# A change to a kernel

A Trainium2 kernel in raw Bass. Each change is traced through the code before it is run; then its result is given, and at the end why.

## The inputs

From the reference program:

~~~python
D_MODEL = 1024
BATCH = 1
SEQ = 256
DEPTH = 2
DEC_BATCH = 8
DEC_SEQ = 8
PAST_LEN = 2048
PAGE_SIZE = 128
MIX_WIDTH = D_MODEL
A_WIDTH = MIX_WIDTH // 2
B_WIDTH = MIX_WIDTH - A_WIDTH
CHUNK_A = 128
A_HEADS = 4
A_HEAD_DIM = A_WIDTH // A_HEADS
B_EXPAND = 128
B_HEADS = B_WIDTH // B_EXPAND
B_DK = B_EXPAND
B_DV = B_WIDTH // B_HEADS
B_QK = B_HEADS * B_DK
CHUNK_B = 64
IN_COLS = 2 * A_WIDTH + 2 * B_QK + 2 * B_WIDTH
SPLITS = [A_WIDTH, 2 * A_WIDTH, 2 * A_WIDTH + B_QK, 2 * A_WIDTH + 2 * B_QK, 2 * A_WIDTH + 2 * B_QK + B_WIDTH]
D_FF = 2816
N_EXPERTS = 8
TOP_K = 2
N_DENSE = (DEPTH + 1) // 2
N_MOE = DEPTH // 2
ALPHA = (2.0 * DEPTH) ** 0.25
BETA = (8.0 * DEPTH) ** -0.25
LN_EPS = 1e-5
RMS_EPS = 1e-6
kernel_name = "hymba_gmlp_hgrn2_deepnorm_adaln_moe_step"
_drawn_inputs = setup_inputs
def setup_inputs(seed: int = 0) -> dict:
    key = jax.random.key(seed)
    ks = jax.random.split(key, 32)
    def nrm(k, shape, scale):
        return jax.random.normal(k, shape, jnp.float32) * scale
    d = D_MODEL
    gate_offset = jnp.concatenate([jnp.zeros((2 * d,), jnp.float32), jnp.ones((d,), jnp.float32),
                                   jnp.zeros((2 * d,), jnp.float32), jnp.ones((d,), jnp.float32)])
    return {
        'x_prompt': nrm(ks[0], (BATCH, SEQ, d), 1.0),
        'x_sample': nrm(ks[1], (DEC_BATCH, DEC_SEQ, d), 1.0),
        'state_hgrn': nrm(ks[2], (DEPTH, DEC_BATCH, B_HEADS, B_DK, B_DV), 0.5),
        'c_prompt': nrm(ks[3], (BATCH, d), 1.0),
        'c_sample': nrm(ks[4], (DEC_BATCH, d), 1.0),
        'w_ada': nrm(ks[5], (DEPTH, d, 6 * d), 0.2 * d ** -0.5),
        'b_ada': nrm(ks[6], (DEPTH, 6 * d), 0.02) + gate_offset,
        'w_in': nrm(ks[7], (DEPTH, d, IN_COLS), d ** -0.5),
        'w_out': nrm(ks[8], (DEPTH, MIX_WIDTH, d), BETA * MIX_WIDTH ** -0.5),
        'a_ln_w': 1.0 + nrm(ks[9], (DEPTH, A_WIDTH), 0.02),
        'a_ln_b': nrm(ks[10], (DEPTH, A_WIDTH), 0.02),
        'a_ws': nrm(ks[11], (DEPTH, A_HEADS, CHUNK_A, CHUNK_A), CHUNK_A ** -0.5),
        'a_bs': 1.0 + nrm(ks[12], (DEPTH, A_HEADS, CHUNK_A), 0.02),
        'lb_logits': nrm(ks[13], (DEPTH, B_QK), 0.5),
        'b_norm_w': 1.0 + nrm(ks[14], (DEPTH, B_DV), 0.02),
        'ln1_w': 1.0 + nrm(ks[15], (DEPTH, d), 0.02),
        'ln1_b': nrm(ks[16], (DEPTH, d), 0.02),
        'ln2_w': 1.0 + nrm(ks[17], (DEPTH, d), 0.02),
        'ln2_b': nrm(ks[18], (DEPTH, d), 0.02),
        'w_ff_gate': nrm(ks[19], (N_DENSE, d, D_FF), d ** -0.5),
        'w_ff_up': nrm(ks[20], (N_DENSE, d, D_FF), d ** -0.5),
        'w_ff_down': nrm(ks[21], (N_DENSE, D_FF, d), BETA * D_FF ** -0.5),
        'w_router': nrm(ks[22], (N_MOE, d, N_EXPERTS), d ** -0.5),
        'e_gate': nrm(ks[23], (N_MOE, N_EXPERTS, d, D_FF), d ** -0.5),
        'e_up': nrm(ks[24], (N_MOE, N_EXPERTS, d, D_FF), d ** -0.5),
        'e_down': nrm(ks[25], (N_MOE, N_EXPERTS, D_FF, d), BETA * D_FF ** -0.5),
    }
def setup_inputs(seed=0):
    import zlib
    import numpy as np
    out = dict(_drawn_inputs(seed))
    spreads = {}
    factors = {'a_ln_w': 8.018, 'a_ln_b': 8.204, 'a_bs': 4.836, 'b_norm_w': 6.038}
    for name, (base, spread) in spreads.items():
        noise = np.random.default_rng([zlib.crc32(name.encode()), seed]).standard_normal(out[name].shape)
        drawn = base * np.exp(spread * noise) if base else spread * noise
        out[name] = __import__('jax').numpy.asarray(drawn.astype(out[name].dtype))
    for name, factor in factors.items():
        out[name] = (out[name] * factor).astype(out[name].dtype)
    return out
~~~

## The kernel

This version passes the check below. Parts that the changes do not touch are left out, as marked.

~~~python
from contextlib import ExitStack
import concourse.bass as bass
from concourse import mybir
ALU = mybir.AluOpType
ACT = mybir.ActivationFunctionType
AX = mybir.AxisListType
F32 = mybir.dt.float32
F32R = mybir.dt.float32r
I32 = mybir.dt.int32
P = 128
class Signal:
    def __init__(self, sem, per=1, base=0):
        self.sem, self.per, self.base = sem, per, base
    def at(self, turn, i=0):
        return turn * self.per + (self.base + i + 1)
def hybrid_trunk(nc, x_prompt, x_sample, state_hgrn, c_prompt, c_sample, w_ada, b_ada, w_in, w_out,
# ... lines 17 to 19 left out
    D = x_prompt.shape[2]
    TP = x_prompt.shape[1]
    NB, DS = x_sample.shape[0], x_sample.shape[1]
    TS = NB * DS
    T = TP + TS
    DEPTH = w_ada.shape[0]
    KD = D // P
# ... lines 27 to 29 left out
    DFF = w_ff_gate.shape[2]
    ALPHA = (2.0 * DEPTH) ** 0.25
    LN_EPS, RMS_EPS = 1e-5, 1e-6
    NM = 6 * KD
    NC = 1 + NB
# ... lines 35 to 40 left out
    CW = 256
    SLOT = KD * CW
    NFC = DFF // CW
# ... lines 44 to 48 left out
    NADA = 6 * D // CW
# ... lines 50 to 79 left out
    NALL = DEPTH * NADA
# ... lines 81 to 87 left out
    LATE = 6
    NEARLY = NALL - 2 * LATE
# ... lines 90 to 121 left out
    with ExitStack() as ctx:
        def sb(name, shape, dt=F32, c=ctx):
            return c.enter_context(nc.sbuf_tensor(name, shape, dt))
        def signal(name, per=1, base=0):
            return Signal(ctx.enter_context(nc.semaphore(name)), per, base)
# ... lines 127 to 129 left out
        xT = sb("xT", [P, KD, T])
        ident = sb("ident", [P, P])
        ones = sb("ones", [P, P])
        col_iota = sb("col_iota", [P, P])
        rep8 = sb("rep8", [DS, TS])
        same_seq = sb("same_seq", [TS, TS])
# ... lines 136 to 142 stand in the diff
        lbv = sb("lbv", [P, DEPTH, 2, H])
        lnA = sb("lnA", [P, DEPTH, 4 * KD])
# ... lines 145 to 148 left out
        nmean = wide[:, 0:T]
# ... lines 150 to 157 left out
        with ExitStack() as c1:
# ... lines 159 to 166 left out
            S = sb("S", [P, H, T], c=c1)
# ... lines 168 to 186 left out
            ms, rs = vmv, vstat
        with ExitStack() as c2:
# ... lines 189 to 191 left out
            with ExitStack() as cx:
                sb("lnx_pad", [P, (NT * NE * P - 4 * T)], c=cx)
                lnx = sb("lnx", [P, 4, T], c=cx)
# ... lines 195 to 207 left out
            before = sb("before", [P, P], c=c2)
# ... lines 209 to 219 left out
        with ExitStack() as c3:
            xtok = sb("xtok", [P, NT, D], c=c3)
            crow = sb("crow", [NC, D], c=c3)
# ... lines 223 to 225 left out
        with ExitStack() as c5:
            xg0 = [sb("xg0_hi", [P, KD, 2 * P], F32R, c=c5), sb("xg0_lo", [P, KD, 2 * P], F32R, c=c5)]
            aT_hi = sb("aT_hi", [P, 4, P], F32R, c=c5)
            aT_lo = sb("aT_lo", [P, 4, P], F32R, c=c5)
            GT = sb("GT", [P, T], F32R, c=c5)
        xg_hi, xg_lo = ([a[i] for a in (xg0, xg1)] for i in range(2))
        bank = [ctx.enter_context(nc.psum_tensor(f"bank{i}", [P, 512], F32)) for i in range(8)]
        rows_in = signal("rows_in")
        crow_in = signal("crow_in")
        x_in = signal("x_in")
        prep_in = signal("prep_in")
        consts = signal("consts")
# ... lines 238 to 305 left out
        sh_mm = signal("sh_mm", 2)
        sh_ready = signal("sh_ready", 2)
# ... lines 308 to 319 stand in the diff
        g_mm = signal("g_mm", 2)
        g_read = signal("g_read", 2)
# ... lines 322 to 366 left out
        f_rs = signal("f_rs")
# ... lines 368 to 373 stand in the diff
        def chunk_source(kind, l, c):
            if kind == "ada":
# ... lines 376 to 385 left out
        def slot_as(slot, kind):
            if kind == "down":
                return slot.rearrange("p (j n) -> p j n", n=D)
            return slot.rearrange("p (k n) -> p k n", n=2 * CW if kind == "ada" else CW)
# ... lines 390 to 451 left out
        def _(pool):
            count = [0]
            def link(ins):
                count[0] += 1
                ins.then_inc(pool_link.sem, 1)
                pool.wait_ge(pool_link.sem, count[0])
# ... lines 458 to 479 left out
            link(pool.affine_select(out=in_seq[:], in_=ones[0:TS, 0:NB], compare_op=ALU.is_ge, fill=0.0, base=0,
# ... lines 481 to 483 left out
            link(pool.tensor_tensor(in_half[:], in_seq[:, 0:NB // 2], in_seq[:, NB // 2:NB], ALU.add))
# ... lines 485 to 487 left out
            link(pool.affine_select(out=lower_e[:], in_=ones[:, 0:NE * NE].rearrange("p (i j) -> p i j", j=NE),
# ... lines 489 to 500 stand in the diff
                                       ALU.subtract).then_inc(less_mean.sem, 1)
            for l in range(DEPTH):
# ... lines 503 to 519 left out
                if l == 0:
                    pool.wait_ge(ada_used.sem, NEARLY)
# ... lines 522 to 557 left out
            for i, n in enumerate(POOL_OUT):
# ... lines 559 to 562 left out
                pool.tensor_tensor(xtok[0:nt, t, cols], xtok[0:nt, t, cols], ln_rows[0:nt, 1, cols], ALU.add).then_inc(out_done[n].sem, 1)
# ... lines 564 to 585 left out
        def ada_wide(p):
            return wide[:] if p < NEARLY // 2 else accT[:].rearrange("p k t -> p (k t)")[:, 0:2 * CW]
# ... lines 588 to 595 left out
        def sum_banks(i):
            return (bank[1], bank[2]) if i else (bank[7], bank[6])
        @block.tensor
        def _(pe):
            def split_mm(out, xh, xl, wh, wl, start, stop, w_moves=False):
# ... lines 601 to 603 left out
                    return pe.matmul(out, xl, wh, start=False, stop=stop)
                pe.matmul(out, wh, xh, start=start, stop=False)
# ... lines 606 to 612 stand in the diff
                if half == 0 and before_it:
                    pe.wait_ge(ada_sum.sem, before_it[-1] + 1)
# ... lines 615 to 627 stand in the diff
                pe.wait_ge(ada_row.sem, p + 1)
                for m in range(4):
                    last = pe.transpose(bank[ada_bank(p)][:, m * P:(m + 1) * P], ada_wide(p)[:, m * P:(m + 1) * P], ident[:])
                last.then_inc(ada_T.sem, 1)
                adas[0] += 1
            def ada_group(l, w, m):
                for i in group_ada.get((w, m), []) if l == 0 else []:
                    ada(i)
# ... lines 636 to 643 left out
            def win_first(l):
                parts_ = [(split_chunk(("win", l, WIN_ORDER[w])), w, m) for w in range(2) for m in range(2)]
                for kk in range(KD):
                    if kk % 2 == 0:
                        pe.wait_ge(h_lo.sem, h_lo.at(l, kk // 2))
                    for (wh, wl), w, m in parts_:
                        cols = slice(m * P, (m + 1) * P)
                        last = split_mm(bank[1 + 2 * w + m][:, 0:T], act_hi[:, kk, :], act_lo[:, kk, :],
                                        wh[:, kk, cols], wl[:, kk, cols], kk == 0, kk == KD - 1)
# ... lines 653 to 658 stand in the diff
                n_proj[0] += 4
            def win(l, w):
                wh, wl = split_chunk(("win", l, WIN_ORDER[w]))
                tok = WIN_ORDER[w] // 2 in (1, 4)
                for m in range(NT if tok else 2):
                    pe.wait_ge(proj_read.sem, n_proj[0] - 1)
                    b = proj_bank(n_proj[0])
                    for kk in range(KD):
# ... lines 667 to 670 left out
                        else:
                            cols = slice(m * P, (m + 1) * P)
# ... lines 673 to 677 left out
                    if (l, w, m) == (0, NWIN - 1, 0):
                        ada_turn()
# ... lines 680 to 689 left out
                                         start=True, stop=True)
                last.then_inc(lvl_done.sem, 1)
# ... lines 692 to 707 stand in the diff
                    pe.wait_ge(x_in.sem, 16 * 2)
                if n >= 2:
# ... lines 710 to 721 left out
            for i in range(ADA_A):
                ada(i)
# ... lines 724 to 732 left out
            for l in range(DEPTH):
                for w in range(NWIN):
# ... lines 735 to 738 left out
                    if w == 2:
                        pe.wait_ge(prep_in.sem, 16 * 4 * (l + 1))
                        if l:
                            pe.wait_ge(ada_sum.sem, NALL // 2)
# ... lines 743 to 756 left out
                for t, t0, n in VTILES:
# ... lines 758 to 760 left out
                    bias = bsr[:] if t < 2 else bsr[:, :, 0:DS].unsqueeze(2).to_broadcast([1, H, NB, DS])
# ... lines 762 to 844 left out
                shift(l, 0)
                for j in range(2, KD):
# ... lines 847 to 861 stand in the diff
                        if kk % 2 == 0:
                            pe.wait_ge(h_lo.sem, h_lo.at(0, 4 + kk // 2))
                        for n, ((wh, wl), b, done) in enumerate(first):
                            cols = slice(n % 2 * P, (n % 2 + 1) * P)
                            last = split_mm(bank[b][:, 0:T], act_hi[:, kk, :], act_lo[:, kk, :], wh[:, kk, cols], wl[:, kk, cols],
# ... lines 867 to 872 stand in the diff
                        if kind == "down":
                            pe.wait_ge(a_lo.sem, a_lo.at(c))
                            for m in range(KD):
                                i = KD * c + m
                                if KD * (NFC - 2) <= i - 3:
                                    pe.wait_ge(d_read.sem, i - 2 - KD * (NFC - 2))
# ... lines 879 to 883 left out
                                                    j == 0, j == 1)
# ... lines 885 to 892 stand in the diff
                            pe.wait_ge(read.sem, read.at(c - 1, m))
                            for kk in range(KD):
                                last = split_mm(bank[b0 + m][:, 0:T], act_hi[:, kk, :], act_lo[:, kk, :],
# ... lines 896 to 905 stand in the diff
                if i >= 4:
# ... lines 907 to 986 left out
            def turn(rd, e, b):
# ... lines 988 to 1103 left out
        def _(act):
            links = [0]
            def link(ins):
                links[0] += 1
                ins.then_inc(act_link.sem, 1)
                act.wait_ge(act_link.sem, links[0])
            done = [0]
            def make_hi(upto):
                while done[0] <= min(upto, NSPLIT - 1):
# ... lines 1113 to 1116 left out
                    act.activation(w_hi[:, i % SPL, :], slot, ACT.Copy).then_inc(hi_ready.sem, 1)
                    done[0] += 1
            def ada_rows(i):
                p, half = divmod(i, 2)
                if half == 0:
                    return
                act.wait_ge(ada_used.sem, i + 1)
                if p:
                    act.wait_ge(ada_T.sem, p)
                act.activation(ada_wide(p), bank[ada_bank(p)][:, :], ACT.Copy).then_inc(ada_row.sem, 1)
            def squares(l, i, m):
                if m == 0:
                    act.wait_ge(sh_mm.sem, sh_mm.at(l, i))
                    act.activation(lnx[:, 2, :], sum_banks(i)[0][:, 0:T], ACT.Copy, scale=1.0 / P).then_inc(sh_ready.sem, 1)
                    act.activation(warm[:], eps[:, 0:1], ACT.Sqrt)
                act.wait_ge(dev_ready.sem, dev_ready.at(l, KD * i + m))
                if m >= 2:
# ... lines 1134 to 1145 stand in the diff
                act.activation(tok_hi[:, t, 512 * half:512 * half + 512], bank[1 + i % 4][:, :], ACT.Copy).then_inc(h2_hi.sem, 1)
            def modulated(l, i, out):
                sh, sc = 3 * KD * i, 3 * KD * i + KD
                for a in range(4):
                    if (l, i) == (0, 0):
                        act.wait_ge(mod_read.sem, mod_read.at(0, 0))
                    else:
                        act.wait_ge(xn_ready.sem, xn_ready.at(l if i else l - 1, 4 * (1 - i) + a))
# ... lines 1154 to 1158 left out
                    for kk in (2 * a, 2 * a + 1):
                        last = act.activation(out[:, kk, 0:TP], xT[:, kk, 0:TP], ACT.Identity, scale=modT[:, sc + kk, 0:1],
                                              bias=modT[:, sh + kk, 0:1])
                    last.then_inc(hp_ready.sem, 1)
                    if (l, i) != (DEPTH - 1, 1):
                        ks = slice(2 * a, 2 * a + 2)
                        act.wait_ge(hp_ready.sem, hp_ready.at(l, 4 * i + a))
                        act.wait_ge(hs_ready.sem, hs_ready.at(l, 4 * i + a))
                        act.activation(act_hi[:, ks, :], out[:, ks, :], ACT.Copy).then_inc(h_hi.sem, 1)
# ... lines 1168 to 1171 left out
            def expert_hi(rd, first, upto):
                for i in range(first, min(upto, NR - 1) + 1):
# ... lines 1174 to 1177 left out
                    act.activation(w_hi[:, (NSPLIT + i) % SPL, :], raw[:, s, :], ACT.Copy).then_inc(hi_ready.sem, 1)
            act.wait_ge(crow_in.sem, 16 * 2)
            act.activation(crow[:], crow[:], ACT.Silu).then_inc(crow_silu.sem, 1)
            for i in range(6):
                ada_rows(i)
            act.wait_ge(vec_ready.sem, 1)
            act.activation(lt[:, 2:4, :], lt[:, 0:2, :], ACT.Exp).then_inc(lt_exp.sem, 1)
            ada_rows(6)
            ada_rows(7)
            make_hi(0)
            evs = [0]
# ... lines 1189 to 1196 stand in the diff
                    what, half = WIN_ORDER[w] // 2, WIN_ORDER[w] % 2
                    for i in [j for kk in range(KD) for j in group_ada.get((0, kk), [])] if (l, w) == (0, 0) else []:
                        ada_rows(i)
                    for m in range(NT if what in (1, 4) else 2):
# ... lines 1201 to 1203 left out
                        if what in (1, 4):
                            t0, n = TILES[m]
                            dst = (vtok if what == 1 else itok)[0:n, m, half * CW:(half + 1) * CW]
                            src, func = b[0:n, 0:CW], ACT.Gelu if what == 1 else ACT.Copy
# ... lines 1208 to 1213 left out
                        for i in group_ada.get((w, m), []) if l == 0 and w > 1 else []:
                            ada_rows(i)
# ... lines 1216 to 1218 left out
                    if w == 2:
                        act.wait_ge(ws_T.sem, ws_T.at(l, 0))
                        act.activation(wsT[:].rearrange("p h t -> p (h t)"), bank[7][:, :], ACT.Copy).then_inc(ws_read.sem, 1)
# ... lines 1222 to 1232 left out
                    if w == 9:
                        act.wait_ge(v_var.sem, v_var.at(l))
                        act.activation(vmv[:, :, 2], vmv[:, :, 1], ACT.Sqrt, bias=eps[:, 0:1]).then_inc(v_sd.sem, 1)
                act.wait_ge(D_ready.sem, D_ready.at(l, NL - 1))
                act.activation(D_[:], D_[:], ACT.Exp).then_inc(E_ready.sem, 1)
                for t, t0, n in VTILES:
                    act.wait_ge(kd_T.sem, kd_T.at(l, t))
                    act.activation(kd[0:n, t, :], bank[3 + t][0:n, :], ACT.Copy).then_inc(kd_ready.sem, 1)
                act.wait_ge(sp_mm.sem, sp_mm.at(l, 0))
                act.activation(kdsp[:, NT * AW:SLOT], bank[6][:, :], ACT.Copy).then_inc(sp_ready.sem, 1)
                act.wait_ge(mx_read.sem, mx_read.at(l, 2))
                act.activation(act_hi[:, 0:H, :], ug[:, 0:H, :], ACT.Copy).then_inc(mix_hi.sem, 1)
                base = split_index[("wout", l, 0)]
                def squared(t):
                    n = VTILES[t][2]
                    act.wait_ge(*((ot_mm.sem, ot_mm.at(l, t)) if t < 2 else (qs_mm.sem, qs_mm.at(l, H - 1))))
                    act.activation(osq[0:n, t % 2, :], bank[(1, 2, 5)[t]][0:n, :], ACT.Square).then_inc(osq_ready.sem, 1)
                def root(i):
# ... lines 1251 to 1253 left out
                    act.activation(ms[0:n, ts, :], ms[0:n, ts, :], ACT.Sqrt, scale=1.0 / P, bias=eps[0:n, 1:2]).then_inc(osd_ready.sem, 1)
                def mixed(t):
                    _, t0, n = VTILES[t]
                    act.wait_ge(ob_ready.sem, ob_ready.at(l, t))
                    act.activation(act_hi[:, H:2 * H, t0:t0 + n], ug[:, H:2 * H, t0:t0 + n], ACT.Copy).then_inc(mix_hi.sem, 1)
                def keep_state(h):
                    act.wait_ge(qs_mm.sem, qs_mm.at(l, h))
                    for b in range(NB):
                        c0 = TP + (b + 1) * DS - 1
                        last = act.activation(states[h][:, b, :], states[h][:, b, :], ACT.Copy, scale=fe[:, h, c0:c0 + 1])
# ... lines 1264 to 1279 left out
                        if j in (2, 4, 6):
                            keep_state(j // 2)
# ... lines 1282 to 1293 stand in the diff
                    for c in range(NFC):
                        for m in range(2):
# ... lines 1296 to 1299 left out
                        make_hi(at[("up", c + 1)] if c < NFC - 1 else at[("down", c)])
# ... lines 1301 to 1303 left out
                        act.activation(dT_hi[c % 2].rearrange("p j t -> p (j t)"), aa[:, :], ACT.Copy).then_inc(a_hi.sem, 1)
                        make_hi(at[("down", c)])
                    make_hi(at[("down", NFC - 1)] + 2)
# ... lines 1307 to 1314 stand in the diff
            act.activation(spread[:, 0:2, 0:P], ident[:].unsqueeze(1).to_broadcast([P, 2, P]), ACT.Copy)
            act.activation(spread[0:TS, 2, P - TS:P], ident[0:TS, 0:TS], ACT.Copy).then_inc(spread_ready.sem, 1)
# ... lines 1317 to 1321 left out
            def gathered(rd, p, f):
                act.wait_ge(gx_mm.sem, gx_mm.at(rd, NF * p + f))
                act.activation(xg_hi[p % 2][:, 2 * f:2 * f + 2, :].rearrange("p k s -> p (k s)"),
                               bank[gather_bank(p, f)][:, :], ACT.Copy).then_inc(xg_hi_ready.sem, 1)
# ... lines 1326 to 1334 left out
            def turned(rd, e, b):
# ... lines 1336 to 1340 left out
                act.activation(aT_hi[:].rearrange("p j s -> p (j s)")[:, 0:w], bank[7][:, 0:w], ACT.Copy).then_inc(ea_hi.sem, 1)
            def weighted(rd, e):
# ... lines 1343 to 1345 left out
                for half in range(2):
                    act.activation(y_hi[:, 512 * half:512 * half + 512], bank[5 + half][:, :], ACT.Copy,
                                   scale=wslot[:, e:e + 1]).then_inc(yw_hi.sem, 1)
            def experts(rd):
# ... lines 1350 to 1356 left out
                for e in range(NE):
# ... lines 1358 to 1370 left out
                    for b in range(1, NEB):
# ... lines 1372 to 1384 left out
                        if b == 2:
# ... lines 1386 to 1390 left out
                            act.activation(GT[:, TP:T], bank[0][:, 2 * MW + P - TS:2 * MW + P], ACT.Copy).then_inc(GT_read.sem, 1)
# ... lines 1392 to 1405 left out
            act.activation(fmv[:, :, 2], fmv[:, :, 1], ACT.Sqrt, bias=eps[:, 0:1]).then_inc(f_sd.sem, 1)
            act.wait_ge(f_rs.sem, 1)
            for n in POOL_OUT:
# ... lines 1409 to 1412 left out
                act.activation(xtok[0:nt, t, cols], xtok[0:nt, t, cols], ACT.Copy, scale=fmv[0:nt, t, 3:4]).then_inc(f_by_rs.sem, 1)
        @block.vector
        def _(dve):
            links = [0]
            def link(ins):
                links[0] += 1
                ins.then_inc(dve_link.sem, 1)
                dve.wait_ge(dve_link.sem, links[0])
            done = [0]
            def make_lo(upto):
                while done[0] <= min(upto, NSPLIT - 1):
                    i = done[0]
                    dve.wait_ge(hi_ready.sem, i + 1)
                    dve.tensor_tensor(w_lo[:, i % SPL, :], raw_slot(landed["w", i][0]),
                                      w_hi[:, i % SPL, :].bitcast(F32), ALU.subtract).then_inc(lo_ready.sem, 1)
                    done[0] += 1
            def expert_lo(rd, first, upto):
                for i in range(first, min(upto, NR - 1) + 1):
                    s, r = moe_raw(i), (NSPLIT + i) % SPL
                    dve.wait_ge(hi_ready.sem, rd * NR + (NSPLIT + i + 1))
                    dve.tensor_tensor(w_lo[:, r, :], raw[:, s, :], w_hi[:, r, :].bitcast(F32),
                                      ALU.subtract).then_inc(lo_ready.sem, 1)
# ... lines 1435 to 1438 left out
            def center(l, i, m):
                if m == 0:
                    dve.wait_ge(sh_ready.sem, sh_ready.at(l, i))
                dve.wait_ge(z_ready.sem, z_ready.at(l, KD * i + m))
                dve.tensor_tensor(xT[:, m, :], xT[:, m, :], lnx[:, 2, :], ALU.subtract).then_inc(dev_ready.sem, 1)
            def quarter(row, a):
# ... lines 1445 to 1460 stand in the diff
                    dve.wait_ge(less_mean.sem, less_mean.at(l, 3 * i + a - 1))
                dve.tensor_tensor(xT[:, ks, :], xT[:, ks, :], quarter(nmean[:], a), ALU.mult).then_inc(xn_ready.sem, 1)
                dve.wait_ge(xn_ready.sem, xn_ready.at(l, 4 * i + a))
            def modulate(l, i, out):
                sh, sc = 3 * KD * i, 3 * KD * i + KD
                def low(a):
                    ks = slice(2 * a, 2 * a + 2)
                    dve.wait_ge(h_hi.sem, h_hi.at(l, 4 * i + a))
                    dve.tensor_tensor(act_lo[:, ks, :], out[:, ks, :], act_hi[:, ks, :].bitcast(F32),
                                      ALU.subtract).then_inc(h_lo.sem, 1)
# ... lines 1471 to 1474 left out
                for a in range(4):
                    ks = slice(2 * a, 2 * a + 2)
                    if (l, i) != (0, 0):
                        normalise(l if i else l - 1, 1 - i, a)
                    link(dve.tensor_tensor(samples(out[:, ks, TP:T]), samples(xT[:, ks, TP:T]), per_seq(sc + 2 * a, 2), ALU.mult))
                    dve.tensor_tensor(samples(out[:, ks, TP:T]), samples(out[:, ks, TP:T]), per_seq(sh + 2 * a, 2),
                                      ALU.add).then_inc(hs_ready.sem, 1)
# ... lines 1482 to 1498 left out
            def modulation(l, part):
                a, b = (0, 2 * KD) if part == 0 else (2 * KD, NM)
                dve.wait_ge(ada_sum.sem, l * (NADA // 2) + b * P // (2 * CW))
                bias = vecT[:, l, V_ADA + a:V_ADA + b].unsqueeze(2).to_broadcast([P, b - a, NC])
# ... lines 1503 to 1505 left out
                if (l, part) != (0, 0):
# ... lines 1507 to 1509 left out
                    scale, shift = modT[:, sc:sc + KD, :], modT[:, sc - KD:sc, :]
# ... lines 1511 to 1522 left out
            def ada_sums(p):
                c = p % (NADA // 2)
                dve.wait_ge(ada_T.sem, p + 1)
                dve.tensor_reduce(bank[0][:, 4 * NC * c:4 * NC * (c + 1)].rearrange("p (m c) -> p m c", c=NC),
                                  bank[ada_bank(p)][:, :].rearrange("p (m g c) -> p m c g", m=4, g=4)[:, :, 0:NC, :],
                                  AX.X, ALU.add).then_inc(ada_sum.sem, 1)
# ... lines 1529 to 1561 left out
            for l in range(DEPTH):
# ... lines 1563 to 1578 left out
                for w in range(NWIN):
# ... lines 1580 to 1586 left out
                    if w == 2:
# ... lines 1588 to 1592 left out
                        dve.tensor_scalar(k[:], fe[:], -1.0, 1.0, ALU.mult, ALU.add).then_inc(fg_ready.sem, 1)
# ... lines 1594 to 1610 left out
                    if w >= 4 and w - 4 < NL - 1:
# ... lines 1612 to 1619 left out
                        dve.tensor_tensor(d4[:, :, :, hb:2 * hb], b4[:, :, :, hb:2 * hb], mid, ALU.subtract).then_inc(D_ready.sem, 1)
# ... lines 1621 to 1691 left out
                def scaled(t):
                    n = VTILES[t][2]
                    dve.tensor_tensor(vtok[0:n, t, :].rearrange("p (h v) -> p h v", v=P),
                                      bank[(1, 2, 5)[t]][0:n, :].rearrange("p (h v) -> p h v", v=P),
                                      rs[0:n, t, 0:H].unsqueeze(2).to_broadcast([n, H, P]), ALU.mult).then_inc(on_ready.sem, 1)
# ... lines 1697 to 1702 left out
                def low_b(t):
                    _, t0, n = VTILES[t]
                    dve.wait_ge(mix_hi.sem, mix_hi.at(l, 1 + t))
                    dve.tensor_tensor(act_lo[:, H:2 * H, t0:t0 + n], ug[:, H:2 * H, t0:t0 + n],
                                      act_hi[:, H:2 * H, t0:t0 + n].bitcast(F32), ALU.subtract).then_inc(mix_lo.sem, 1)
# ... lines 1708 to 1720 left out
                dve.tensor_tensor(act_lo[:, 0:H, :], ug[:, 0:H, :], act_hi[:, 0:H, :].bitcast(F32),
                                  ALU.subtract).then_inc(mix_lo.sem, 1)
# ... lines 1723 to 1729 left out
                for h in range(H):
                    last = dve.scalar_tensor_tensor(stp[:, h, :], stp[:, h, :], fe[:, h, TP - 1:TP], bank[6][:, h * P:(h + 1) * P],
                                                    ALU.mult, ALU.add)
# ... lines 1733 to 1744 left out
                for m in range(KD):
                    if m:
                        make_lo(min(base + m // 2 + 2, base + NWO + 1 if l == 0 else base + NWO - 1))
                    if m in (3, 5, 7):
# ... lines 1749 to 1761 stand in the diff
                deviation(l, 0)
                modulate(l, 1, hf)
                if l == 0:
                    at = {key: split_index[(key[0], 0, key[1])] for key in FFN_ORDER}
                    def gather_down(c):
                        for m in range(KD):
                            i = KD * c + m
                            dve.wait_ge(d_mm.sem, i + 1)
                            if c < NFC - 2:
                                if c:
                                    dve.wait_ge(d_added.sem, d_added.at(c - 1, m))
                                    ins = dve.tensor_tensor(accT[:, m, :], accT[:, m, :], bank[5 + i % 3][:, 0:T], ALU.add)
# ... lines 1774 to 1778 left out
                            last = add_gated(m, bank[5 + i % 3], 5 * KD, (d_read.sem, d_read.at(c - NFC + 2, m)), (d_read.sem, 1))
# ... lines 1780 to 1785 left out
                    def flush():
                        for m in range(KD):
                            dve.wait_ge(d_added.sem, d_added.at(NFC - 3, m))
# ... lines 1789 to 1800 left out
                    def low_part(c):
                        dve.wait_ge(a_hi.sem, a_hi.at(c))
                        dve.tensor_tensor(dT_lo[c % 2].rearrange("p j t -> p (j t)"), aa[:, :],
                                          dT_hi[c % 2].rearrange("p j t -> p (j t)").bitcast(F32), ALU.subtract).then_inc(a_lo.sem, 1)
# ... lines 1805 to 1827 left out
            def tokens_low(i):
# ... lines 1829 to 1832 left out
                dve.tensor_tensor((tok_hi if t == 2 else tok_lo)[r0:P, t, cols], bank[1 + i % 4][r0:P, :],
                                  tok_hi[r0:P, t, cols].bitcast(F32), ALU.subtract).then_inc(h2_lo.sem, 1)
# ... lines 1835 to 1840 left out
            dve.tensor_tensor(lg[:, 1], lg[:, 0], over_e(0), ALU.subtract).then_inc(rt_sub.sem, 1)
# ... lines 1842 to 1863 left out
            dve.tensor_scalar(cnt[:, 9:10], cnt[:, 8:9], P + 0.5, 1.0, ALU.is_gt, ALU.add).then_inc(sc_read.sem, 1)
            link(dve.tensor_scalar(cnt[:, 10:11], cnt[:, 8:9], 2 * P + 0.5, None, ALU.is_gt))
            dve.tensor_tensor(rounds_i[:], cnt[:, 9:10], cnt[:, 10:11], ALU.add).then_inc(rounds_ready.sem, 1)
# ... lines 1867 to 1880 left out
            dve.tensor_tensor(spread[:, :, P + NE:MW], comb, spread[:, :, P:P + NE].bitcast(F32),
                              ALU.subtract).then_inc(spread_ready.sem, 1)
            def gathered(rd, p, f):
                dve.wait_ge(xg_hi_ready.sem, xg_hi_ready.at(rd, NF * p + f))
                ks = slice(2 * f, 2 * f + 2)
                dve.tensor_tensor(xg_lo[p % 2][:, ks, :].rearrange("p k s -> p (k s)"), bank[gather_bank(p, f)][:, :],
                                  xg_hi[p % 2][:, ks, :].rearrange("p k s -> p (k s)").bitcast(F32),
                                  ALU.subtract).then_inc(xg_lo_ready.sem, 1)
# ... lines 1889 to 1898 left out
            def turned(rd, e, b):
                w = EB[b][1]
                dve.wait_ge(ea_hi.sem, ea_hi.at(rd, NEB * e + b))
                dve.tensor_tensor(aT_lo[:].rearrange("p j s -> p (j s)")[:, 0:w], bank[7][:, 0:w],
                                  aT_hi[:].rearrange("p j s -> p (j s)")[:, 0:w].bitcast(F32), ALU.subtract).then_inc(ea_lo.sem, 1)
            def weighted(rd, e):
                for half in range(2):
                    cols = slice(512 * half, 512 * half + 512)
                    dve.wait_ge(yw_hi.sem, yw_hi.at(rd, 2 * e + half))
                    dve.scalar_tensor_tensor(y_lo[:, cols], bank[5 + half][:, :], wslot[:, e:e + 1], y_hi[:, cols].bitcast(F32),
                                             ALU.mult, ALU.subtract).then_inc(yw_lo.sem, 1)
            def scattered(rd, e, m):
# ... lines 1911 to 1914 left out
                elif e:
                    dve.wait_ge(sc_read.sem, sc_read.at(rd, KD * (e - 1) + m))
                    dve.tensor_tensor(accT[:, m, :], accT[:, m, :], b[:, 0:T], ALU.add).then_inc(sc_read.sem, 1)
# ... lines 1918 to 2061 left out
~~~

## The check

Each version is built for the chip and then run in the instruction-level simulator with its race detector on. The run must end, and the outputs must be finite and agree with the reference within bounds. A version can fail by a data race, a semaphore race, a deadlock, NaN or inf, wrong values, a read of memory that it has not written, or a refusal by the build. The simulator fills memory that was never written with NaN and refuses most reads of bytes that still belong to an earlier tile.

## Change 1, to the kernel above

~~~diff
--- before.py
+++ after.py
@@ -136,7 +136,7 @@
         in_seq = sb("in_seq", [TS, NB])
         in_half = sb("in_half", [TS, NB // 2])
         lower_e = sb("lower_e", [P, NE, NE])
-        eps = sb("eps", [P, 2])
+        eps = sb("eps", [P, 3])
         cT = sb("cT", [P, KD, 32])
         NV = NM + 4 * KD + H + 1
         vecT = sb("vecT", [P, DEPTH, NV])
@@ -308,12 +308,10 @@
         dev_ready = signal("dev_ready", 2 * KD)
         sq_ready = signal("sq_ready", 2 * KD)
         sq_used = signal("sq_used", 2 * KD)
-        sum_mm = signal("sum_mm", 2)
-        md_ready = signal("md_ready", 2)
+        stat_mm = signal("stat_mm", 2 * 3)
+        stat_act = signal("stat_act", 2 * 5)
+        stat_dve = signal("stat_dve", 2 * 2)
         less_mean = signal("less_mean", 2 * 3)
-        msq_ready = signal("msq_ready", 2)
-        var_ready = signal("var_ready", 2)
-        sd_ready = signal("sd_ready", 2)
         xn_ready = signal("xn_ready", 8)
         y_ready = signal("y_ready")
         x_ready = signal("x_ready", 2)
@@ -368,6 +366,11 @@
         f_by_rs = signal("f_by_rs")
         out_done = [signal(f"out_done{i}") for i in range(2 * NT)]
         outs = signal("outs")
+        TQ = T // 4
+        LN_SUM = 1.0 / (32.0 * D)
+        QUARTER_SUMS, MEAN_SUMS, ROOT_ROWS = range(3)
+        SUMS_COPIED, MEAN_SQUARED, MEAN_COPIED, ROOTED, ROOT_COPIED = range(5)
+        VARIANCE, INVERSE = range(2)
         block = ctx.enter_context(nc.Block())
         def tiled(ap):
             return ap.rearrange("(k p) n -> p k n", p=P)
@@ -489,12 +492,13 @@
                                     compare_op=ALU.is_ge, fill=0.0, base=-1, pattern=[[1, NE], [-1, NE]],
                                     channel_multiplier=0))
             link(pool.memset(eps[:, 0:1], LN_EPS))
+            link(pool.memset(eps[:, 2:3], 32.0 * 32.0 * LN_EPS))
             pool.memset(eps[:, 1:2], RMS_EPS).then_inc(consts.sem, 1)
             def minus_mean(l, i):
-                pool.wait_ge(md_ready.sem, md_ready.at(l, i))
+                pool.wait_ge(stat_act.sem, stat_act.at(l, 5 * i + MEAN_COPIED))
                 pool.wait_ge(sq_ready.sem, sq_ready.at(l, KD * i + KD - 1))
                 pool.wait_ge(dev_ready.sem, dev_ready.at(l, KD * i + KD - 1))
-                pool.wait_ge(sum_mm.sem, sum_mm.at(l, i))
+                pool.wait_ge(sq_used.sem, sq_used.at(l, KD * i + KD - 1))
                 for a in range(1, 4):
                     ks = slice(2 * a, 2 * a + 2)
                     pool.tensor_tensor(xT[:, ks, :], xT[:, ks, :], lnx[:, 3, :].unsqueeze(1).to_broadcast([P, 2, T]),
@@ -606,7 +610,7 @@
                 pe.matmul(out, wh, xl, start=False, stop=False)
                 return pe.matmul(out, wl, xh, start=False, stop=stop)
             adas = [0]
-            def ada(i):
+            def ada(i, turn=True):
                 w = slot_as(loaded(pe, ("ada", i)), "ada")
                 p, half = divmod(i, 2)
                 before_it = [j for j in range(p) if ada_bank(j) == ada_bank(p)]
@@ -615,13 +619,13 @@
                 if half == 0 and p == FREE_7 + 1 - FREE_7 % 2:
                     pe.wait_ge(ws_read.sem, ws_read.at(0, 1))
                 if half == 0 and p == NEARLY // 2 + 1:
-                    pe.wait_ge(var_ready.sem, var_ready.at(0, 0))
+                    pe.wait_ge(xn_ready.sem, xn_ready.at(0, 0))
                 b = bank[ada_bank(p)]
                 for g in range(4):
                     last = pe.matmul(b[32 * g:32 * g + 32, :], cT[:, 4 * half + g, :], w[:, g, :],
                                      start=(half == 0), stop=(half == 1))
                 last.then_inc(ada_used.sem, 1)
-                if half == 0 and p - adas[0] == 1:
+                if turn and half == 0 and p - adas[0] == 1:
                     ada_turn()
             def ada_turn():
                 p = adas[0]
@@ -653,6 +657,8 @@
                         if kk == KD - 1:
                             last.then_inc(proj.sem, 1)
                     ada_group(l, 0, kk)
+                    if l and kk in (5, 7):
+                        ada_turn()
                 ada_group(l, 1, 0)
                 if l:
                     ada_turn()
@@ -692,16 +698,35 @@
             def shift(l, i):
                 pe.wait_ge(z_ready.sem, z_ready.at(l, KD * i))
                 pe.matmul(sum_banks(i)[0][:, 0:T], ones[:], xT[:, 0, :], start=True, stop=True).then_inc(sh_mm.sem, 1)
-            def sums(l, i, m):
-                a, b = sum_banks(i)
+            def pair_sums(l, i, m):
+                a = sum_banks(i)[0]
                 if m == 0:
                     pe.wait_ge(sh_ready.sem, sh_ready.at(l, i))
-                pe.wait_ge(dev_ready.sem, dev_ready.at(l, KD * i + m))
-                last = pe.matmul(a[:, 0:T], ones[:], xT[:, m, :], start=(m == 0), stop=(m == KD - 1))
-                if m == KD - 1:
-                    last.then_inc(sum_mm.sem, 1)
-                pe.wait_ge(sq_ready.sem, sq_ready.at(l, KD * i + m))
-                pe.matmul(b[:, 0:T], ones[:], lnx[:, m % 2, :], start=(m == 0), stop=(m == KD - 1)).then_inc(sq_used.sem, 1)
+                pe.wait_ge(dev_ready.sem, dev_ready.at(l, KD * i + m + 1))
+                pe.wait_ge(sq_ready.sem, sq_ready.at(l, KD * i + m + 1))
+                first, end = m == 0, m == KD - 2
+                for j in range(2):
+                    pe.matmul(a[32 * j:32 * j + 32, 0:T], ones[:, 0:32], xT[:, m + j, :], start=first, stop=end)
+                for j in range(2):
+                    last = pe.matmul(a[64 + 32 * j:96 + 32 * j, 0:T], ones[:, 0:32], lnx[:, j, :], start=first, stop=end)
+                    last.then_inc(sq_used.sem, 1)
+            def statistics(l, i):
+                a, b = sum_banks(i)
+                pe.wait_ge(stat_act.sem, stat_act.at(l, 5 * i + SUMS_COPIED))
+                for r in range(2):
+                    rs = slice(64 * r, 64 * r + 64)
+                    for j in range(4):
+                        last = pe.matmul(a[32 * j:32 * j + 32, TQ * r:TQ * (r + 1)], ones[rs, 0:32], lnx[rs, 0, TQ * j:TQ * (j + 1)],
+                                         start=True, stop=True)
+                last.then_inc(stat_mm.sem, 1)
+                pe.matmul(b[:, 0:T], ones[0:64, :], lnx[0:64, 0, :], start=True, stop=True).then_inc(stat_mm.sem, 1)
+            def spread_root(l, i):
+                pe.wait_ge(stat_dve.sem, stat_dve.at(l, 2 * i + INVERSE))
+                for j in range(4):
+                    js = slice(32 * j, 32 * j + 32)
+                    last = pe.matmul(sum_banks(i)[0][:, 512 - T + TQ * j:512 - T + TQ * (j + 1)], ones[js, :], nmean[js, 0:TQ],
+                                     start=True, stop=True)
+                last.then_inc(stat_mm.sem, 1)
             def turn_x(n):
                 t, t0, nt = VTILES[n // 2]
                 if n == 0:
@@ -847,15 +872,19 @@
                     pe.wait_ge(wo_read.sem, wo_read.at(l, j - 2))
                     half_out(j, 0)
                     half_out(j, 1)
-                    sums(l, 0, j - 2)
+                    if j % 2:
+                        pair_sums(l, 0, j - 3)
                     if j in (2, 4, 6):
                         pe.wait_ge(st_new.sem, st_new.at(l, j // 2 - 1))
                         new_states(j // 2, bank[3:5])
-                sums(l, 0, KD - 2)
-                sums(l, 0, KD - 1)
+                pair_sums(l, 0, KD - 2)
+                statistics(l, 0)
                 if l == 0:
-                    for i in range(NEARLY, NEARLY + LATE):
-                        ada(i)
+                    ada(NEARLY, turn=False)
+                spread_root(l, 0)
+                if l == 0:
+                    for i in range(NEARLY + 1, NEARLY + LATE):
+                        ada(i, turn=False)
                     first = [(split_chunk((kind, 0, 0)), b0 + m, done) for kind, b0, done in (("gate", 1, g_mm), ("up", 3, u_mm))
                              for m in range(2)]
                     for kk in range(KD):
@@ -867,6 +896,8 @@
                                             kk == 0, kk == KD - 1)
                             if kk == KD - 1:
                                 last.then_inc(done.sem, 1)
+                        if kk in (5, 7):
+                            ada_turn()
                     ada_turn()
                     for kind, c in FFN_ORDER[2:]:
                         wh, wl = split_chunk((kind, 0, c))
@@ -885,8 +916,8 @@
                                 last.then_inc(d_mm.sem, 1)
                                 if c == NFC - 1 and m == 2:
                                     shift(l, 1)
-                                if c == NFC - 1 and m >= 4:
-                                    sums(l, 1, m - 4)
+                                if c == NFC - 1 and m == 6:
+                                    pair_sums(l, 1, 0)
                             continue
                         done, read, b0 = (g_mm, g_read, 1) if kind == "gate" else (u_mm, a_ready, 3)
                         for m in range(2):
@@ -896,10 +927,13 @@
                                                 wh[:, kk, m * P:(m + 1) * P], wl[:, kk, m * P:(m + 1) * P],
                                                 kk == 0, kk == KD - 1)
                             last.then_inc(done.sem, 1)
-                    for m in range(KD - 4, KD):
-                        sums(l, 1, m)
-                    for i in range(NEARLY + LATE, NALL):
-                        ada(i)
+                    for m in range(2, KD, 2):
+                        pair_sums(l, 1, m)
+                    statistics(l, 1)
+                    ada(NEARLY + LATE, turn=False)
+                    spread_root(l, 1)
+                    for i in range(NEARLY + LATE + 1, NALL):
+                        ada(i, turn=False)
             rows_of = [[(0, P, 0)], [(0, P, P)], [(0, TS, TP), (TS, P, TP)]]
             def turn_tokens(i):
                 half, t = H2[i]
@@ -1134,12 +1168,17 @@
                     act.wait_ge(sq_used.sem, sq_used.at(l, KD * i + m - 2))
                 act.activation(lnx[:, m % 2, :], xT[:, m, :], ACT.Square).then_inc(sq_ready.sem, 1)
             def deviation(l, i):
-                act.wait_ge(sum_mm.sem, sum_mm.at(l, i))
-                a = sum_banks(i)[0][:, 0:T]
-                act.activation(lnx[:, 3, :], a, ACT.Copy, scale=1.0 / D).then_inc(md_ready.sem, 1)
-                act.activation(lnx[:, 2, :], a, ACT.Square, scale=1.0 / D).then_inc(msq_ready.sem, 1)
-                act.wait_ge(var_ready.sem, var_ready.at(l, i))
-                act.activation(nmean[:], nmean[:], ACT.Sqrt, bias=eps[:, 0:1]).then_inc(sd_ready.sem, 1)
+                a, b = sum_banks(i)
+                act.wait_ge(sq_used.sem, sq_used.at(l, KD * i + KD - 1))
+                act.activation(lnx[:, 0, :], a[:, 0:T], ACT.Copy).then_inc(stat_act.sem, 1)
+                act.wait_ge(stat_mm.sem, stat_mm.at(l, 3 * i + QUARTER_SUMS))
+                act.activation(lnx[:, 2, 0:TQ], a[:, 0:TQ], ACT.Square, scale=LN_SUM).then_inc(stat_act.sem, 1)
+                act.wait_ge(stat_mm.sem, stat_mm.at(l, 3 * i + MEAN_SUMS))
+                act.activation(lnx[:, 3, :], b[:, 0:T], ACT.Copy, scale=LN_SUM).then_inc(stat_act.sem, 1)
+                act.wait_ge(stat_dve.sem, stat_dve.at(l, 2 * i + VARIANCE))
+                act.activation(nmean[:, 0:TQ], nmean[:, 0:TQ], ACT.Sqrt, scale=32.0 * 32.0, bias=eps[:, 2:3]).then_inc(stat_act.sem, 1)
+                act.wait_ge(stat_mm.sem, stat_mm.at(l, 3 * i + ROOT_ROWS))
+                act.activation(nmean[:], a[:, 512 - T:512], ACT.Copy).then_inc(stat_act.sem, 1)
             def tokens_high(i):
                 half, t = H2[i]
                 act.wait_ge(h2_T.sem, i + 1)
@@ -1189,8 +1228,8 @@
             for l in range(DEPTH):
                 modulated(l, 0, hmix)
                 if l:
-                    ada_rows(NALL - 2)
-                    ada_rows(NALL - 1)
+                    for i in range(NEARLY + LATE, NALL):
+                        ada_rows(i)
                 base = split_index[("win", l, WIN_ORDER[0])]
                 for w in range(NWIN):
                     make_hi(min(base + w + 2, base + NWIN - 1))
@@ -1282,12 +1321,9 @@
                 squares(l, 0, KD - 2)
                 squares(l, 0, KD - 1)
                 deviation(l, 0)
-                if l == 0:
-                    for i in range(NEARLY, NEARLY + 4):
-                        ada_rows(i)
                 modulated(l, 1, hf)
                 if l == 0:
-                    for i in range(NEARLY + 4, NEARLY + LATE):
+                    for i in range(NEARLY, NEARLY + LATE):
                         ada_rows(i)
                     at = {key: split_index[(key[0], 0, key[1])] for key in FFN_ORDER}
                     make_hi(at[("gate", 1)])
@@ -1307,8 +1343,6 @@
                     for m in range(KD):
                         squares(l, 1, m)
                     deviation(l, 1)
-                    for i in range(NEARLY + LATE, NALL - 2):
-                        ada_rows(i)
             act.wait_ge(rt_mm.sem, 1)
             act.activation(lgT[:], bank[5][0:NE, 0:T], ACT.Copy).then_inc(rt_row.sem, 1)
             tokens_high(2)
@@ -1445,16 +1479,19 @@
                 return row.unsqueeze(1).to_broadcast([P, 2, T])
             def minus_mean(l, i, a):
                 ks = slice(2 * a, 2 * a + 2)
-                link(dve.tensor_tensor(xT[:, ks, :], xT[:, ks, :], quarter(lnx[:, 3, :], a), ALU.subtract))
+                link(dve.scalar_tensor_tensor(xT[:, ks, :], quarter(sum_banks(i)[1][:, 0:T], a), -LN_SUM, xT[:, ks, :],
+                                              ALU.mult, ALU.add))
             def deviation(l, i):
                 dve.wait_ge(dev_ready.sem, dev_ready.at(l, KD * i + KD - 1))
-                dve.wait_ge(msq_ready.sem, msq_ready.at(l, i))
-                dve.wait_ge(sq_used.sem, sq_used.at(l, KD * i + KD - 1))
-                dve.scalar_tensor_tensor(nmean[:], sum_banks(i)[1][:, 0:T], 1.0 / D, lnx[:, 2, :], ALU.mult,
-                                         ALU.subtract).then_inc(var_ready.sem, 1)
+                dve.wait_ge(stat_act.sem, stat_act.at(l, 5 * i + MEAN_SQUARED))
+                dve.wait_ge(stat_mm.sem, stat_mm.at(l, 3 * i + QUARTER_SUMS))
+                dve.scalar_tensor_tensor(nmean[:, 0:TQ], sum_banks(i)[0][:, TQ:2 * TQ], LN_SUM, lnx[:, 2, 0:TQ], ALU.mult,
+                                         ALU.subtract).then_inc(stat_dve.sem, 1)
+                dve.wait_ge(stat_mm.sem, stat_mm.at(l, 3 * i + MEAN_SUMS))
                 minus_mean(l, i, 0)
-                dve.wait_ge(sd_ready.sem, sd_ready.at(l, i))
-                link(dve.reciprocal(nmean[:], nmean[:]))
+                dve.wait_ge(stat_act.sem, stat_act.at(l, 5 * i + ROOTED))
+                dve.reciprocal(nmean[:, 0:TQ], nmean[:, 0:TQ]).then_inc(stat_dve.sem, 1)
+                dve.wait_ge(stat_act.sem, stat_act.at(l, 5 * i + ROOT_COPIED))
             def normalise(l, i, a):
                 ks = slice(2 * a, 2 * a + 2)
                 if a:
@@ -1749,13 +1786,15 @@
                         renew(m // 2, bank[3:5])
                         if m == 3:
                             expand(3)
+                    if m >= 2:
+                        center(l, 0, m - 1)
                     dve.wait_ge(wo_mm.sem, wo_mm.at(l, m))
                     add_gated(m, bank[1 + m % 2], gt, (wo_read.sem, wo_read.at(l, m)), (wo_read.sem, 1)).then_inc(z_ready.sem, 1)
                     if m == 0:
                         renew(0, bank[3:5])
                         expand(2)
-                    else:
-                        center(l, 0, m - 1)
+                    if m == 1:
+                        center(l, 0, 0)
                     if m == 1 and l == 0:
                         modulation(1, 0)
                 center(l, 0, KD - 1)
~~~

### Trace

1. The hunks, in order.
- `eps` grows to [P, 3]; the pool sets column 2 to 1024·LN_EPS.
- `sum_mm`, `md_ready`, `msq_ready`, `var_ready`, `sd_ready` give way to `stat_mm` (6 per layer), `stat_act` (10), `stat_dve` (4).
- Constants: T = 256 + 64 = 320, TQ = 80, LN_SUM = 1/32768.
- Pool `minus_mean` waits on MEAN_COPIED and `sq_used`.
- PE `ada` gains `turn`; one wait moves to `xn_ready`; `win_first` turns at kk 5, 7.
- PE `sums` becomes `pair_sums`, `statistics`, `spread_root` on a, b = banks 7, 6 (i = 0) or 1, 2 (i = 1).
- PE call sites in the out-projection and FFN change.
- ACT `deviation` is rewritten; `ada_rows` calls move.
- DVE `minus_mean` reads bank b directly; `deviation` is rewritten; `center` moves earlier.

2. Values. `pair_sums` leaves, in bank a, quadrants 0, 1 = sums of even and odd chunks, quadrants 2, 3 = sums of squares, each on 32 equal partitions. Each quadrant has its own group with `start=first`, so no start clears another group's bits. ACT copies a[:, 0:320] to `lnx[:, 0, :]`. A contraction over 64 partitions gives 32 × the total over D, and LN_SUM undoes it. Root: sqrt(1024·var + 1024·eps) = 32·sd; `spread_root` sums 32 copies of 1/(32·sd) = 1/sd into columns 192 + 80j. The `start=True` of r = 1 clears bits, not the data in columns 0:80. The arithmetic agrees.

3. Counts. `sq_used` gets 2 per pair, 8 per (l, i), 16 in layer 0 = 2·KD. `stat_mm` 3, `stat_act` 5, `stat_dve` 2 per (l, i), as declared. For (0, 0): QUARTER_SUMS = 1, MEAN_SUMS = 2, ROOT_ROWS = 3; SUMS_COPIED..ROOT_COPIED = 1..5. Each semaphore has one incrementing engine. `eps[:, 2:3]` is linked before the `consts` increment.

4. `lnx[:, 0/1]` reuse. `squares(m)` waits `sq_used` ≥ m − 1: m = 2 needs the first square matmul of pair 0 (reader of row 0), m = 3 the second. Pair 0 needs `sq_ready` ≥ 2. For i = 0, `pair_sums(0)` stands at j = 3 and needs centers 0, 1; DVE issues `center(1)` at m = 2 ahead of `wo_mm` m = 2. At j = 5 the PE needs center 3 and squares 2, 3; center 3 is issued at m = 4 ahead of `wo_mm` m = 4. No cycle among these lines; ACT's placement of `squares` is left out.

5. Bank a, row tiles in `statistics`. The loop, for (0, 0) on bank 7:
- r = 0: operands on partitions 0:64, outputs quadrants 0..3, columns 0:80.
- r = 1: operands on partitions 64:128, outputs quadrants 0..3, columns 80:160.
The Trainium skill, "TensorE: Matmul & The Clock Gate", states that the row tile comes from the operands' start partition and that matmuls on different row groups run concurrently. So r = 0, j and r = 1, j are row tiles 0 and 64 writing the same bank and quadrant. Does any line separate them? The loop holds no `wait_ge`; the sole increment follows the eighth matmul. The Trainium skill, "PSUM — Partial Sum Buffer", states that different row tiles may not access one bank at the same time, that software must synchronise them, and that such writes raise the collision error; a different column of the bank does not help. In-order start and end of matmuls do not prevent overlap. This is an unordered bank conflict.

6. `spread_root`. j = 0..3 use `ones[js, :]`, `nmean[js, 0:TQ]` on partitions 0, 32, 64, 96, M = 128, all four quadrants of bank a, columns 192, 272, 352, 432 onward. Four row tiles write one bank back to back with one wait ahead of them and none between. The same conflict as step 5, met later.

7. Bank b, ACT against DVE. ACT: `wait_ge(stat_mm, MEAN_SUMS)` then `activation(lnx[:, 3, :], b[:, 0:T], Copy)`. DVE: `wait_ge(stat_mm, MEAN_SUMS)` then `minus_mean(l, i, 0)` reading `sum_banks(i)[1][:, 0:T]`. What has DVE waited on from ACT by then? Only `stat_act` ≥ MEAN_SQUARED (2); the copy of b raises 3. What has ACT waited on from DVE? VARIANCE is waited only after the copy. Both reads of bank 6, all quadrants, are released by `stat_mm` = 2 with no edge either way. The same PSUM page counts a ScalarE read with a VectorE read on one bank and quadrant as a collision with wrong data. In the old code ACT read only a and DVE only b, so this pair is new.

8. Bank a, ACT against DVE and PE. The Square read a[:, 0:80] raises MEAN_SQUARED, which DVE waits on before reading a[:, 80:160]: ordered. `statistics` overwrites a after SUMS_COPIED. `spread_root` waits INVERSE, behind both reads. The final ACT copy waits ROOT_ROWS, which also follows the PE's read of `nmean[js, 0:TQ]`, so overwriting `nmean` is safe.

9. Operands. `minus_mean` has one PSUM input and one SBUF input; the variance op likewise. `quarter` broadcasts on a free dim. Matmul outputs start at 0/32/64/96 and stay inside 512 columns. None of these is an illegal operand by the printed lines.

10. `lnx[:, 2, 0:TQ]` is overwritten after `sq_used` reaches 8, hence after `dev_ready` of center 7, its last reader. `lnx[:, 0, :]` is rewritten by the next `squares(0)` behind ACT's wait on ROOT_ROWS.

11. The late `ada` calls. `ada(NEARLY, turn=False)` writes `bank[ada_bank(p)]` during the statistics; `ada_bank` is left out, so its overlap with a and b cannot be formed. Turns: kk 5, kk 7 and the final one give 3 for LATE/2 = 3 pairs, in both places. `ada_wide(p)` is `accT` for these p, so `nmean` inside `wide` is untouched. For i = 1, `pair_sums(2)` needs centers 2, 3 from lines left out.

12. Weighing. Arithmetic, counts and SBUF orderings close. Three PSUM bank conflicts stand unordered in printed lines: the row tiles in `statistics` (first met, layer 0, bank 7, present on every schedule), the ACT and DVE reads of bank 6 right after, and the row tiles of `spread_root`. No deadlock shows ahead of them. The forecast is a failure as a PSUM bank conflict, reported as a data race, first at `statistics(0, 0)`.

Verdict before the run: it fails with a data race (chance of passing: 17 in 100).

### Result

The version failed with a data race.

~~~text
PsumBankConflict: PSUM bank conflict (core 0): PE WRITE(bank7) and the earlier PE WRITE(bank7) both use PSUM bank 7, partitions 0-31, and nothing orders them: the earlier instruction is PE instruction #1323 and engine PE is only synchronized with PE instructions through #1322. PSUM collision: two Tensor Engine matmuls from different row tiles (stationary operands at SBUF partitions 0 and 64, tiling mode 64x32) write the same PSUM bank quadrant (partitions 0-31 and 0-31) without ordering. The PE array runs different row tiles of one tiling mode concurrently; on trn2 this is NRT error 1004 (PSUM_COLLISION) at 4 or more fp32 columns per matmul and silently wrong sums at 1-2 columns.
Prior Instruction I-3102 :  PE Matmult wait:S[stat_act]>=1 out=[dt.float32@bank7_set:[[512, 32], [1, 80]]] in=[dt.float32@lnx_set:[[1280, 64], [1, 80]], dt.float32@ones_set:[[128, 64], [1, 32]]] start_tensor_calc=True stop_tensor_calc=True tile_size=(64, 32) tile_position=(0, 0) 
Current Instruction I-3106 :  PE Matmult out=[dt.float32@bank7_set+80:[[512, 32], [1, 80]]] in=[dt.float32@lnx_set+81920:[[1280, 64], [1, 80]], dt.float32@ones_set+8192:[[128, 64], [1, 32]]] start_tensor_calc=True stop_tensor_calc=True tile_size=(64, 32) tile_position=(64, 0) 
~~~

## Trying a fix

Step 5 found it: I-3102 and I-3106 are the r = 0 and r = 1 matmuls at j = 0, tile rows 0 and 64, on bank 7, partitions 0-31. Waits must separate row tiles; steps 6 and 7 name the two sibling faults, mended likewise.

~~~diff
--- before.py
+++ after.py
@@ -309,5 +309,5 @@
         sq_ready = signal("sq_ready", 2 * KD)
         sq_used = signal("sq_used", 2 * KD)
-        stat_mm = signal("stat_mm", 2 * 3)
+        stat_mm = signal("stat_mm", 2 * 7)
         stat_act = signal("stat_act", 2 * 5)
         stat_dve = signal("stat_dve", 2 * 2)
@@ -369,5 +369,6 @@
         TQ = T // 4
         LN_SUM = 1.0 / (32.0 * D)
-        QUARTER_SUMS, MEAN_SUMS, ROOT_ROWS = range(3)
+        LOW_SUMS, QUARTER_SUMS, MEAN_SUMS, FIRST_ROOT = range(4)
+        ROOT_ROWS = FIRST_ROOT + 3
         SUMS_COPIED, MEAN_SQUARED, MEAN_COPIED, ROOTED, ROOT_COPIED = range(5)
         VARIANCE, INVERSE = range(2)
@@ -719,5 +720,7 @@
                         last = pe.matmul(a[32 * j:32 * j + 32, TQ * r:TQ * (r + 1)], ones[rs, 0:32], lnx[rs, 0, TQ * j:TQ * (j + 1)],
                                          start=True, stop=True)
-                last.then_inc(stat_mm.sem, 1)
+                    last.then_inc(stat_mm.sem, 1)
+                    if r == 0:
+                        pe.wait_ge(stat_mm.sem, stat_mm.at(l, 7 * i + LOW_SUMS))
                 pe.matmul(b[:, 0:T], ones[0:64, :], lnx[0:64, 0, :], start=True, stop=True).then_inc(stat_mm.sem, 1)
             def spread_root(l, i):
@@ -725,7 +728,8 @@
                 for j in range(4):
                     js = slice(32 * j, 32 * j + 32)
-                    last = pe.matmul(sum_banks(i)[0][:, 512 - T + TQ * j:512 - T + TQ * (j + 1)], ones[js, :], nmean[js, 0:TQ],
-                                     start=True, stop=True)
-                last.then_inc(stat_mm.sem, 1)
+                    if j:
+                        pe.wait_ge(stat_mm.sem, stat_mm.at(l, 7 * i + FIRST_ROOT + j - 1))
+                    pe.matmul(sum_banks(i)[0][:, 512 - T + TQ * j:512 - T + TQ * (j + 1)], ones[js, :], nmean[js, 0:TQ],
+                              start=True, stop=True).then_inc(stat_mm.sem, 1)
             def turn_x(n):
                 t, t0, nt = VTILES[n // 2]
@@ -1172,11 +1176,11 @@
                 act.wait_ge(sq_used.sem, sq_used.at(l, KD * i + KD - 1))
                 act.activation(lnx[:, 0, :], a[:, 0:T], ACT.Copy).then_inc(stat_act.sem, 1)
-                act.wait_ge(stat_mm.sem, stat_mm.at(l, 3 * i + QUARTER_SUMS))
+                act.wait_ge(stat_mm.sem, stat_mm.at(l, 7 * i + QUARTER_SUMS))
                 act.activation(lnx[:, 2, 0:TQ], a[:, 0:TQ], ACT.Square, scale=LN_SUM).then_inc(stat_act.sem, 1)
-                act.wait_ge(stat_mm.sem, stat_mm.at(l, 3 * i + MEAN_SUMS))
+                act.wait_ge(stat_mm.sem, stat_mm.at(l, 7 * i + MEAN_SUMS))
                 act.activation(lnx[:, 3, :], b[:, 0:T], ACT.Copy, scale=LN_SUM).then_inc(stat_act.sem, 1)
                 act.wait_ge(stat_dve.sem, stat_dve.at(l, 2 * i + VARIANCE))
                 act.activation(nmean[:, 0:TQ], nmean[:, 0:TQ], ACT.Sqrt, scale=32.0 * 32.0, bias=eps[:, 2:3]).then_inc(stat_act.sem, 1)
-                act.wait_ge(stat_mm.sem, stat_mm.at(l, 3 * i + ROOT_ROWS))
+                act.wait_ge(stat_mm.sem, stat_mm.at(l, 7 * i + ROOT_ROWS))
                 act.activation(nmean[:], a[:, 512 - T:512], ACT.Copy).then_inc(stat_act.sem, 1)
             def tokens_high(i):
@@ -1485,8 +1489,8 @@
                 dve.wait_ge(dev_ready.sem, dev_ready.at(l, KD * i + KD - 1))
                 dve.wait_ge(stat_act.sem, stat_act.at(l, 5 * i + MEAN_SQUARED))
-                dve.wait_ge(stat_mm.sem, stat_mm.at(l, 3 * i + QUARTER_SUMS))
+                dve.wait_ge(stat_mm.sem, stat_mm.at(l, 7 * i + QUARTER_SUMS))
                 dve.scalar_tensor_tensor(nmean[:, 0:TQ], sum_banks(i)[0][:, TQ:2 * TQ], LN_SUM, lnx[:, 2, 0:TQ], ALU.mult,
                                          ALU.subtract).then_inc(stat_dve.sem, 1)
-                dve.wait_ge(stat_mm.sem, stat_mm.at(l, 3 * i + MEAN_SUMS))
+                dve.wait_ge(stat_act.sem, stat_act.at(l, 5 * i + MEAN_COPIED))
                 minus_mean(l, i, 0)
                 dve.wait_ge(stat_act.sem, stat_act.at(l, 5 * i + ROOTED))
~~~

Each later row tile now waits for the earlier one's completion, and DVE reads bank b only after ACT's copy. `stat_mm` rises 7 times per (l, i): two quarter steps, one mean step, four root steps; all five readers use 7 * i. ACT's copy needs nothing from DVE first, so no wait cycle forms. The main risk is a hidden deadlock or bank conflict in the moved `ada` turns, since `ada_bank` is left out. Chance of passing: 77 in 100.

The patched version passed the check.

The pass confirms that the patch cures the row-tile fault, though the patched version was not run on a chip. The waits for steps 6 and 7 were not tested alone. The row tiles give up their overlap. Two phrases are wrong: "Waits must separate row tiles", as separate banks would also do, and "all five readers": six wait lines use 7 * i, three on ACT, one on DVE, two on PE.

## Why change 1 failed

The Trainium skill, "PSUM — Partial Sum Buffer", decides it: different row tiles of one tiling mode may not write one bank and quadrant together, and software keeps them apart. Before the change, `sums` contracted over all 128 partitions, so there was only one row tile; ACT read only bank a and DVE only bank b. At 80 columns a chip would report error 1004, so it is harmed too.

The trace in hindsight. Step 5 decided it. Steps 4 and 11 rested partly on left-out lines (ACT's placement of `squares`, `ada_bank`, the centers for i = 1). The failing run stopped before the faults of steps 6 and 7, so no run showed either; the patched version orders both. Its pass also shows that the check meets no deadlock or bank conflict in the moved `ada` calls that step 11 left open.

To carry over. When a change slices matmul operands to start at different partitions (0, 32, 64, 96), list each matmul's row tile, bank and quadrant. Two row tiles of one tiling mode writing the same bank and quadrant need a wait or an explicit drain between them, or separate banks or quadrants, even at disjoint columns.
